# A change to a kernel

A Trainium2 kernel in raw Bass. Each change is traced through the code before it is run; then its result is given, and at the end why.

## The inputs

From the reference program:

~~~python
D_MODEL = 1024
BATCH = 1
SEQ = 1024
DEPTH = 1
DEC_BATCH = 8
DEC_SEQ = 8
PAST_LEN = 1024
PAGE_SIZE = 128
N_MIXERS = 4
GROUP_WIDTH = D_MODEL // N_MIXERS
GROUP_HEADS = 4
HEAD_DIM = GROUP_WIDTH // GROUP_HEADS
HG_DK = HEAD_DIM
HG_DV = HEAD_DIM
GLA_DK = HEAD_DIM // 2
GLA_DV = HEAD_DIM
GLA_GATE_RANK = 16
GLA_GATE_NORM = 16.0
GLA_CHUNK = 32
RW_DECAY_RANK = 32
RW_A_RANK = 32
RW_GATE_RANK = 64
RW_PROJ = 3 * GROUP_WIDTH + RW_DECAY_RANK + RW_A_RANK + RW_GATE_RANK
RW_GN_EPS = 64e-5
SB_BLOCK = 128
SB_BIAS_INIT = -6.0
D_FF = 4 * D_MODEL
RMS_EPS = 1e-6
IN_WIDTHS = (GROUP_WIDTH, GROUP_WIDTH, GROUP_WIDTH, GROUP_WIDTH,
             RW_PROJ,
             GROUP_WIDTH, GROUP_WIDTH, GROUP_WIDTH,
             GROUP_HEADS * GLA_DK, GROUP_HEADS * GLA_DK, GROUP_WIDTH, GLA_GATE_RANK, GROUP_WIDTH)
IN_COLS = sum(IN_WIDTHS)
F32 = jnp.float32
kernel_name = 'hymba_style_hgrn2_rwkv7_stickbreak_gla_step'
~~~

The reference program's inputs, by name, type and shape:

~~~text
x_prompt: float32 [1, 1024, 1024]
x_sample: float32 [8, 8, 1024]
cache_sb_k: float32 [1, 80, 128, 4, 64]
cache_sb_v: float32 [1, 80, 128, 4, 64]
page_table: int32 [8, 8]
state_hgrn: float32 [1, 8, 4, 64, 64]
state_rwkv: float32 [1, 8, 4, 64, 64]
state_rwkv_shift: float32 [1, 8, 896]
state_gla: float32 [1, 8, 4, 32, 64]
norm_mix_pre: float32 [1, 1024]
norm_mix_post: float32 [1, 1024]
norm_ffn_pre: float32 [1, 1024]
norm_ffn_post: float32 [1, 1024]
w_in: float32 [1, 1024, 3472]
w_out: float32 [1, 1024, 1024]
w_up: float32 [1, 1024, 4096]
w_down: float32 [1, 4096, 1024]
hg_lb: float32 [1, 256]
hg_norm: float32 [1, 64]
rw_mu: float32 [1, 896]
rw_w0: float32 [1, 256]
rw_w2: float32 [1, 32, 256]
rw_a0: float32 [1, 256]
rw_a2: float32 [1, 32, 256]
rw_g2: float32 [1, 64, 256]
rw_k_k: float32 [1, 256]
rw_k_a: float32 [1, 256]
rw_r_k: float32 [1, 4, 64]
rw_ln_w: float32 [1, 256]
rw_ln_b: float32 [1, 256]
sb_bias: float32 [1, 4]
gla_a2: float32 [1, 16, 128]
gla_a_b: float32 [1, 128]
gla_norm: float32 [1, 64]
~~~

## The kernel

This version passes the check below. Parts that the changes do not touch are left out, as marked.

~~~python
import itertools
import math
from contextlib import ExitStack
import concourse.bass as bass
from concourse import mybir
F32 = mybir.dt.float32
F32R = mybir.dt.float32r
BF16 = mybir.dt.bfloat16
U32 = mybir.dt.uint32
I32 = mybir.dt.int32
ALU = mybir.AluOpType
ACT = mybir.ActivationFunctionType
# ... lines 13 to 53 left out
def build(nc, A, O):
# ... lines 55 to 57 left out
    with ctx:
        sems = {}
        def S(name):
            if name not in sems:
                sems[name] = ctx.enter_context(nc.semaphore(name))
            return sems[name]
        NWORDS = 53208
        with nc.sbuf_tensor("arena", [P, NWORDS], F32) as arena_tensor:
# ... lines 66 to 166 left out
        def chain(eng, engine):
            def step(ins):
                ins.then_inc(*did(engine))
                eng.wait_ge(*so_far(engine))
# ... lines 171 to 202 left out
        def make_constants(pool):
# ... lines 204 to 208 left out
            for lv, m in enumerate(LEVELS[3:]):
                v = up_mask[:, lv, :].rearrange("p (j h i) -> p j h i", h=2, i=m)[:, :, 1, :]
# ... lines 211 to 216 left out
            for lv, m in enumerate(LEVELS):
# ... lines 218 to 227 left out
                for q in range(2):
                    half = slice(64 * q, 64 * q + 64)
                    step(pool.tensor_tensor(low_half[half, lv, :], mask_tmp[half, half], ident[half, half], ALU.add))
            for q in range(2):
                half = slice(64 * q, 64 * q + 64)
                step(pool.tensor_tensor(up_pair[half, :], up_mask[half, 3, half], ident[half, half], ALU.add))
                for lv in range(3, 7):
                    step(pool.tensor_copy(up_half[half, lv - 3, :], up_mask[half, lv - 3, half]))
# ... lines 236 to 334 left out
        def three(pe, out, w_hi, w_lo, x_hi, x_lo, first, last):
            pe.matmul(out, w_hi, x_hi, start=first, stop=False)
# ... lines 337 to 390 left out
        def project_act(act):
            act.wait_ge(S("hT"), 2 * NT)
            act.wait_ge(S("shiftT"), 1)
            for n, (name, kind, a, tg) in enumerate(JOBS):
# ... lines 395 to 415 left out
                elif name in ("gq", "gk"):
                    dst = (gqT if name == "gq" else gkT)[:, t0:t0 + tw]
                elif name == "ga":
# ... lines 419 to 439 left out
        def stage_landed(eng):
            for slot in range(STAGES):
                eng.wait_ge(S(f"stage{slot}"), 16 * len(range(slot, len(NAT_JOBS), STAGES)))
# ... lines 443 to 475 left out
        def sb_tensor(pe):
# ... lines 477 to 503 left out
            def outputs(n):
                pr, G, kt, q0, w, c0, hg = sb_geometry(n)
                if n == 0:
                    pe.wait_ge(S("sv_in"), 32)
                pe.wait_ge(S("sb_w"), n + 1)
                if kt == 4 * G + 3 and hg >= 2:
                    pe.wait_ge(S("sb_o"), hg - 1)
                for c in range(2):
                    h = 2 * pr + c
                    ins = pe.matmul(ps[64 * c:64 * c + 64, 6 + hg % 2, c0:512], sv_n[:, kt, h * HD:(h + 1) * HD],
                                    sb_w[:, n % 2, c, 0:w], start=(kt == 4 * G + 3), stop=(kt == 0),
                                    skip_group_check=True)
                ins.then_inc(S("sb_pv"), 1)
            for n in range(3):
                scores(n)
            for n in range(SBN):
                exponents(n)
                if n >= 1:
                    outputs(n - 1)
                if n + 3 < SBN:
                    scores(n + 3)
            outputs(SBN - 1)
# ... lines 526 to 628 left out
        def page_rows(eng, name, b, j):
            n = b * NPG + NPG - j
            page = eng.value_load(page_ids[0:1, n:n + 1], min_val=0, max_val=A[name].shape[1] - 1)
# ... lines 632 to 655 left out
        def decode_tensor(pe):
# ... lines 657 to 708 left out
            def outputs(j):
                pe.wait_ge(S("sb_w"), SBN + j + 1)
                if j == 0:
                    for g in range(2):
                        ins = pe.matmul(ps[:, 4, g * GW:(g + 1) * GW], d_w[0:SMP, g * P:(g + 1) * P],
                                        sv_n[0:SMP, NT - 1, :], start=(g == 0), stop=False, skip_group_check=True)
                else:
                    pe.wait_ge(S(f"d_v{j % 2}"), 128 * ((j + 1) // 2))
                    for b in range(NB):
                        rws, c0 = slice(32 * (b % 4), 32 * (b % 4) + 32), b // 4 * GW
                        ins = pe.matmul(ps[rws, 4, c0:c0 + GW], d_w[:, 32 * b:32 * b + 32], v_page[:, j % 2, b, :],
                                        start=False, stop=(j == NPG), skip_group_check=True)
                ins.then_inc(S("sb_pv"), 1)
# ... lines 722 to 724 left out
            for j in range(NPG + 1):
# ... lines 726 to 733 left out
                outputs(j)
# ... lines 735 to 846 left out
        LW = NR + 3 * NT * GW + 3 * 9 * 2 * P
        la_att = at(LW, 2, H, P)
# ... lines 849 to 867 left out
        LT = 2 * NT
# ... lines 869 to 877 left out
        def la_loaded(eng, n):
            slot = n % LA_RING
            eng.wait_ge(S(f"w_in{slot}"), 16 * (len(range(slot, len(W_UNITS), RSLOTS)) + n // LA_RING + 1))
        def la_prompt_tiles(n):
            return sum(not la_tile(j)[4] for j in range(n))
        def la_gate_logits_tensor(pe):
            pe.wait_ge(S("sb_o"), 4)
            for tg, (t0, tw) in enumerate(EG):
                ins = pe.matmul(ps[:, 5 + tg, 0:tw], gla_a2[0:16, :], gaT[0:16, t0:t0 + tw], start=True,
                                stop=True)
            ins.then_inc(S("gla_logit"), 1)
        def la_gate_logits_act(act):
            act.wait_ge(S("gla_logit"), 1)
            act.wait_ge(S("g_kx"), 1)
            for tg, (t0, tw) in enumerate(EG):
                ins = act.activation(la_g(2)[:, t0:t0 + tw], ps[:, 5 + tg, 0:tw], ACT.Identity,
                                     bias=PAR["gla_ab"])
            ins.then_inc(S("gla_x"), 1)
        def la_gate_clip(dve, a):
            if a == 2:
                dve.wait_ge(S("gla_x"), 1)
            x = la_g(2) if a == 2 else hfT[:, a, :]
            dve.tensor_scalar(la_tmp(a), x, -40.0, None, ALU.max).then_inc(S("g_clip"), 1)
        def la_gate_ln(act, a):
            act.wait_ge(S("g_clip"), a + 1)
            act.activation(la_tmp(a), la_tmp(a), ACT.Exp, scale=-1.0).then_inc(*did("act"))
            act.wait_ge(*so_far("act"))
            act.activation(la_tmp(a), la_tmp(a), ACT.Ln, bias=one_col).then_inc(S("g_l"), 1)
        def la_gate_log(dve, a):
            x = la_g(2) if a == 2 else hfT[:, a, :]
            dve.wait_ge(S("g_l"), a + 1)
            dve.scalar_tensor_tensor(la_g(a), la_tmp(a), -1.0, x, ALU.mult, ALU.min).then_inc(*did("dve"))
            dve.wait_ge(*so_far("dve"))
            dve.tensor_tensor_scan(la_b[:, a, :], la_reset, la_g(a), 0.0, ALU.mult, ALU.add)\
                .then_inc(*did("dve"))
            if a < 2:
                dve.tensor_tensor(hfT[:, a, :], la_g(a), hfT[:, a, :], ALU.subtract).then_inc(*did("dve"))
                dve.wait_ge(*so_far("dve"))
                dve.tensor_tensor(la_c[:, a, :], la_b[:, a, :], hfT[:, a, :], ALU.subtract).then_inc(S("g_kx"), 1)
        def la_gate_k(act, a):
            act.wait_ge(S("g_kx"), a + 1)
            act.activation(hfT[:, a, :], hfT[:, a, :], ACT.Exp).then_inc(S("hg_k"), 1)
        def la_gates_vector(dve, j):
            if j == 1:
                dve.memset(la_reset, 1.0).then_inc(*did("dve"))
                dve.wait_ge(*so_far("dve"))
                dve.memset(la_reset[:, 0:T].rearrange("p (i t) -> p i t", t=P)[:, :, 0:1], 0.0)\
                    .then_inc(*did("dve"))
                dve.memset(la_reset[:, T:TOK].rearrange("p (i t) -> p i t", t=NS)[:, :, 0:1], 0.0)\
                    .then_inc(*did("dve"))
            if 2 <= j <= 4:
                la_gate_log(dve, j - 2)
            if 1 <= j <= 3:
                la_gate_clip(dve, j - 1)
        def la_gates_act(act, j):
            if 1 <= j <= 3:
                la_gate_ln(act, j - 1)
            if j == 2:
                la_gate_logits_act(act)
            if 4 <= j <= 5:
                la_gate_k(act, j - 4)
        def la_clear_vector(dve):
            dve.wait_ge(S("sb_z"), SBN + NPG + 1)
            dve.wait_ge(S("sb_pv"), SBN + NPG + 1)
            dve.wait_ge(*so_far("dve"))
            dve.memset(la_att, 0.0).then_inc(S("la_zero"), 1)
            dve.memset(hg_state, 0.0).then_inc(S("la_zero"), 1)
            dve.memset(gla_state, 0.0).then_inc(S("la_zero"), 1)
        def la_load_sync(sp):
            sp.wait_ge(S("d_o"), 4)
            for a in range(2):
                for c in range(2):
                    sp.dma_start(hg_s0[64 * c:64 * c + 64, a, :, :],
                                 A["state_hgrn"][0, :, 2 * a + c, :, :].rearrange("b d e -> d b e"))\
                        .then_inc(S("la_s0"), 16)
            for h in range(H):
                sp.dma_start(gla_s0[32 * h:32 * h + 32, 0, :, :],
                             A["state_gla"][0, :, h, :, :].rearrange("b d e -> d b e")).then_inc(S("la_s0"), 16)
            for n in range(LA_RING, LT):
                sp.wait_ge(S("la_o"), n - LA_RING + 1)
                sp.wait_ge(S("la_gr"), n - LA_RING + 1)
                la_load_tile(sp, n)
        def la_halves(m, t):
# ... lines 961 to 977 stand in the diff
                if half == 1:
                    ins = eng.tensor_tensor(x[:, :, :, 1, :], y[:, :, :, 1, :], mid, ALU.subtract)
                else:
                    ins = eng.tensor_tensor(x[:, :, :, 0, :], mid, y[:, :, :, 0, :], ALU.subtract)
            if half == 0:
                L = NS if smp else P
                blocks = lambda t: t.rearrange("p a (j t) -> p a j t", t=L)
# ... lines 985 to 991 stand in the diff
            act.wait_ge(S("la_xr"), n + 1)
            act.wait_ge(S("la_xl"), n + 1)
            lv0 = la_levels(smp)[0][0]
            for part in (slice(lv0, 7), slice(8, 9)):
                x = la_x[:, n % 3, part, 0:w]
                act.activation(x, x, ACT.Exp, scale=M.gscale)
            if smp:
                if n >= NT:
                    act.wait_ge(S("la_decay"), 1)
                act.activation(la_gl[:, 0:M.nd * NB].rearrange("p (a b) -> p a b", a=M.nd),
                               M.b[:, :, c0 + NS - 1:c0 + r:NS], ACT.Exp, scale=M.gscale)
            act.activation(la_x[:, n % 3, 7, 0:w].rearrange("p (a t) -> p a t", a=M.nd),
                           M.b[:, :, c0:c0 + r], ACT.Exp, scale=M.gscale).then_inc(S("la_exp"), 1)
        def la_times(eng, n, half, done):
            M, i, r, c0, smp = la_tile(n)
            eng.wait_ge(S("la_exp"), n + 1)
            if n == 0:
                eng.wait_ge(S("hg_k"), 2)
            y = (M.q if half == 1 else M.k)[:, :, c0:c0 + r]
            for lv, m in la_levels(smp):
                x = la_halves(m, la_x[:, n % 3, lv, 0:M.nd * r].rearrange("p (a t) -> p a t", a=M.nd))
                ins = eng.tensor_tensor(x[:, :, :, half, :], x[:, :, :, half, :],
                                        la_halves(m, y)[:, :, :, half, :], ALU.mult)
            x = la_x[:, n % 3, 7 if half == 1 else 8, 0:M.nd * r].rearrange("p (a t) -> p a t", a=M.nd)
            eng.tensor_tensor(x, x, y, ALU.mult).then_inc(S(done), 1)
        def la_o(n):
            return ps[:, 5 + 2 * (n % 2), 0:GW]
        def la_keys_ready(pe, n):
            if la_tile(n)[0].folded:
                pe.wait_ge(S("la_exp"), n + 1)
            else:
                pe.wait_ge(S("la_tl"), n - NT + 1)
        def la_bank(g, slot):
            return ps[:, 2 * g:2 * g + 2, 128 * (slot % 4):128 * (slot % 4) + 128].rearrange(
                "p b (s t) -> p b s t", s=2)
        def la_heads(n):
            return la_att[:, n % 2, :, :].rearrange("p (s b) t -> p b s t", b=2)
        def la_scores(pe, n, g):
            M, i, r, c0, smp = la_tile(n)
            for pos in range(2):
                if pos == 1 and not M.folded:
                    ins.then_inc(S("la_rows"), 1)
                    pe.wait_ge(S("la_rows"), sum(2 - la_tile(j)[4] for j in range(NT, n)) + (g if not smp else 0) + 1)
                for slot in range(4 * g, 4 * g + 4):
                    for hh, j in ((0, 0), (1, 1), (0, 1), (1, 0)):
                        h = 2 * pos + hh
                        a, rws = M.head(h)
                        half = slice(64 * j, 64 * j + 64)
                        if 64 * j >= r or slot == 0 and j == 1:
                            continue
                        if slot == 7:
                            lhs, rhs = (t[rws, a, c0:c0 + r][:, half] for t in (M.k, M.q))
                        else:
                            x = la_x[rws, n % 3, slot, a * r:(a + 1) * r]
                            lhs, rhs = x[:, half], x[:, 64:128] if slot == 0 else x[:, half]
                        ins = pe.matmul(la_bank(g, slot)[half, hh, pos, :], lhs, rhs, start=True, stop=True,
                                        skip_group_check=True)
            return ins
        def la_tensor(pe):
            def direct_scores(n):
                if la_tile(n)[4]:
                    return
                pe.wait_ge(S("la_tr"), n + 1)
                la_keys_ready(pe, n)
                if la_prompt_tiles(n):
                    pe.wait_ge(S("la_attX"), la_prompt_tiles(n))
                la_scores(pe, n, 0).then_inc(S("la_sc"), 1)
            def masked_scores(n):
                pe.wait_ge(S("la_tr"), n + 1)
                la_keys_ready(pe, n)
                if n >= 1:
                    pe.wait_ge(S("la_attD"), n)
                la_scores(pe, n, 1).then_inc(S("la_att"), 1)
            def turns(n):
                if n >= 1:
                    pe.wait_ge(S("la_kn"), min(n, LT))
                if n >= 4:
                    pe.wait_ge(S("la_mix"), n - 3)
                if n == NT or n == LT:
                    pe.wait_ge(S("la_snew"), sum(M.nd for M in MIX[:n // NT]))
                if n < LT:
                    M, i, r, c0, smp = la_tile(n)
                    for a in range(M.nd):
                        ins = pe.transpose(ps[0:r, 4, a * P:(a + 1) * P], la_x[:, n % 3, 8, a * r:(a + 1) * r],
                                           ident)
                if n >= 3:
                    r = rows((n - 3) % NT)
                    pe.wait_ge(S("la_on"), n - 2)
                    for a in range(2):
                        ins = pe.transpose(ps[:, 4, GW + a * P:GW + a * P + r],
                                           la_o_n[0:r, (n - 3) % 2, a * P:(a + 1) * P], ident[0:r, 0:r])
                ins.then_inc(S("la_turn"), 1)
            def clear_states(M):
                pe.matmul(ps[:, 6, 0:GW], ident, M.state, start=True, stop=True, skip_group_check=True)
            def outputs(n):
                M, i, r, c0, smp = la_tile(n)
                pe.wait_ge(S("la_attD"), n + 1)
                la_loaded(pe, n)
                if n >= 1:
                    pe.wait_ge(S("la_S"), n)
                if n >= 2:
                    pe.wait_ge(S("la_on"), n - 1)
                o = la_o(n)
                v = la_vg[:, n % LA_RING, 0, :]
                heads = [(h, slice(h * HD, (h + 1) * HD)) for h in range(H)]
                if smp:
                    k = MIX.index(M)
                    pe.wait_ge(S("la_it"), k + 1)
                    for pos in range(2):
                        pe.matmul(o[0:r, pos * P:(pos + 1) * P], la_it[:, pos, :], ident, start=(pos == 0),
                                  stop=False, skip_group_check=True)
                    for h, hc in heads:
                        ins = pe.matmul(o[0:r, hc], la_att[0:r, n % 2, h, 0:r], v[0:r, hc], start=False,
                                        stop=True, skip_group_check=True)
                    ins.then_inc(S("la_o"), 1)
                    pe.wait_ge(S("la_vexp"), k + 1)
                    for h in range(H):
                        a, rws = M.head(h)
                        kc = a * P + rws.start
                        ins = pe.matmul(ps[rws, (4, 6)[a], :], la_kn[0:r, n % 2, kc:kc + M.dk], la_vx[0:r, h, :, :],
                                        start=True, stop=True)
                    ins.then_inc(S("la_bigs"), 1)
                    return
                for a in range(M.nd):
                    w = GW // M.nd
# ... lines 1117 to 1122 stand in the diff
                                        stop=(half.start == 0), skip_group_check=True)
                ins.then_inc(S("la_first"), 1)
                pe.wait_ge(S("la_kn"), n + 1)
                for h, hc in heads:
                    a, rws = M.head(h)
                    pe.matmul(ps[rws, 6, hc], la_kn[:, n % 2, a * P + rws.start:a * P + rws.stop], v[:, hc],
                              start=True, stop=True, skip_group_check=True)
                pe.wait_ge(S("la_first"), la_prompt_tiles(n + 1))
                for h, hc in heads:
                    ins = pe.matmul(o[64:128, hc], la_att[0:64, n % 2, h, 64:128], v[0:64, hc], start=False,
                                    stop=True, skip_group_check=True)
                ins.then_inc(S("la_o"), 1)
            def sample_inter(n):
                M, i, r, c0, smp = la_tile(n)
                pe.wait_ge(S("la_s0"), 16 * 8)
                pe.wait_ge(S("la_S"), n)
                pe.wait_ge(S("la_kn"), n + 1)
                pe.wait_ge(S("la_mix"), n - 2)
                for pos in range(2):
                    for b in range(NB):
                        for hh in range(2):
                            a, rws = M.head(2 * pos + hh)
                            c = a * r + b * NS
                            ins = pe.matmul(ps[64 * hh:64 * hh + 64, (4, 6)[pos], b * NS:(b + 1) * NS],
                                            M.s0[rws, a, b, :], la_x[rws, n % 3, 7, c:c + NS], start=True, stop=True,
                                            skip_group_check=True)
                ins.then_inc(S("la_bigi"), 1)
            pe.wait_ge(S("d_o"), 4)
            pe.wait_ge(S("la_zero"), 3)
            clear_states(HG)
            direct_scores(0)
            masked_scores(0)
            turns(0)
            for n in range(LT):
# ... lines 1157 to 1165 stand in the diff
                if n + 1 < LT:
                    masked_scores(n + 1)
                turns(n + 1)
            turns(LT + 1)
            turns(LT + 2)
        def la_mask(dve, step, n):
            M, i, r, c0, smp = la_tile(n)
            def level(slot):
                return dve.copy_predicated(la_heads(n)[0:r, :, :, 0:64],
                                           up_half[0:r, slot - 3, :].bitcast(U32).unsqueeze(1).unsqueeze(1)
                                           .broadcast_to([r, 2, 2, 64]), la_bank(slot // 4, slot)[0:r])
            if n >= 2:
# ... lines 1178 to 1191 stand in the diff
                dve.nop().then_inc(S("la_S"), 1)
                return
            dve.wait_ge(S("la_o"), n + 1)
            dve.wait_ge(S("la_dl"), la_prompt_tiles(n + 1))
            w = GW // M.nd
            for a in range(M.nd):
                blk = M.state[:, a * w:(a + 1) * w]
                ins = dve.scalar_tensor_tensor(blk, blk, la_dlast[:, n % 2, a:a + 1], ps[:, 6, a * w:(a + 1) * w],
                                               ALU.mult, ALU.add)
            ins.then_inc(S("la_S"), 1)
        def la_normalise(dve, n):
            M, i, r, c0, smp = la_tile(n)
            o = la_o(n)[0:r, :]
            dve.wait_ge(S("la_gr"), n + 1)
            if n >= 2:
                dve.wait_ge(S("la_turn"), n + 2)
            dve.tensor_tensor(la_o_n[0:r, n % 2, :], o, la_gr[0:r, n % 2, :], ALU.mult).then_inc(S("la_on"), 1)
        def la_sample_vector(dve, n):
            M, i, r, c0, smp = la_tile(n)
            k = MIX.index(M)
            dve.wait_ge(S("la_decay"), k + 1)
            dve.wait_ge(S("la_bigs"), k + 1)
            for a in range(M.nd):
                dve.tensor_tensor(M.s0[:, a, :, :], M.s0[:, a, :, :],
                                  ps[:, (4, 6)[a], :].rearrange("p (b e) -> p b e", b=NB), ALU.add)\
                    .then_inc(S("la_snew"), 1)
        def la_vector(dve):
            step = chain(dve, "dve")
            for n in range(2):
# ... lines 1221 to 1239 stand in the diff
                M, i, r, c0, smp = la_tile(n)
                la_loaded(pool, n)
                pool.wait_ge(S("la_rs"), n + 1)
                if n >= 2:
                    pool.wait_ge(S("la_on"), n - 1)
                per_head = lambda t: t.rearrange("p (h e) -> p h e", h=H)
                pool.tensor_tensor(per_head(la_gr[0:r, n % 2, :]), per_head(la_vg[0:r, n % LA_RING, 1, :]),
                                   la_ss[0:r, n % 2, :].unsqueeze(2).broadcast_to([r, H, HD]), ALU.mult)\
                    .then_inc(S("la_gr"), 1)
            def sample_values(n):
                r, k = rows(n % NT), n // NT
                la_loaded(pool, n)
                if k:
                    pool.wait_ge(S("la_bigs"), k)
                pool.tensor_tensor(la_vx[0:r], la_vg[0:r, n % LA_RING, 0, :].rearrange("p (h e) -> p h e", h=H)
                                   .unsqueeze(2).broadcast_to([r, H, NB, HD]),
                                   seqmask[0:r, :].unsqueeze(1).unsqueeze(3).broadcast_to([r, H, NB, HD]), ALU.mult)\
                    .then_inc(S("la_vexp"), 1)
            def sample_decay(n):
                M = la_tile(n)[0]
                pool.wait_ge(S("la_exp"), n + 1)
                pool.wait_ge(S("la_bigi"), n // NT + 1)
                pool.tensor_tensor(M.s0, M.s0, la_gl[:, 0:M.nd * NB].rearrange("p (a b) -> p a b", a=M.nd)
                                   .unsqueeze(3).broadcast_to([P, M.nd, NB, HD]), ALU.mult)\
                    .then_inc(S("la_decay"), 1)
            for n in range(3):
                la_diffs(pool, n, 0, "la_xl")
            for n in range(LT):
                if NT <= n + 2 < LT:
                    la_times(pool, n + 2, 0, "la_tl")
                if n + 3 < LT:
                    la_diffs(pool, n + 3, 0, "la_xl")
                if la_tile(n)[4]:
                    sample_decay(n)
                gates(n)
                if n + 1 < LT and la_tile(n + 1)[4]:
                    sample_values(n + 1)
                if la_tile(n)[1] == NT - 2:
                    M = la_tile(n)[0]
                    pool.wait_ge(S("la_S"), n + 1)
                    for h in range(H):
                        a, rws = M.head(h)
                        pool.dma_start(M.out_p[0, 0, h], M.state[rws, h * HD:(h + 1) * HD])\
                            .then_inc(S("states_out"), 16)
            for M in MIX:
                pool.wait_ge(S("la_snew"), sum(m.nd for m in MIX[:MIX.index(M) + 1]))
                for h in range(H):
                    a, rws = M.head(h)
                    pool.dma_start(M.out_s[0, :, h].rearrange("b d e -> d b e"), M.s0[rws, a, :, :])\
                        .then_inc(S("states_out"), 16)
        def la_act(act):
            def last_decay(n):
                M, i, r, c0, smp = la_tile(n)
                if smp:
                    return
                if n >= 2:
                    act.wait_ge(S("la_S"), n - 1)
                act.activation(la_dlast[:, n % 2, 0:M.nd].unsqueeze(2), M.b[:, :, c0 + r - 1:c0 + r], ACT.Exp,
                               scale=M.gscale).then_inc(S("la_dl"), 1)
            def direct(n):
                M, i, r, c0, smp = la_tile(n)
                if smp:
                    return
                act.wait_ge(S("la_sc"), la_prompt_tiles(n + 1))
                act.wait_ge(S("la_zero"), 3)
                if n >= 2:
                    act.wait_ge(S("la_o"), n - 1)
                act.activation(la_heads(n)[0:64, :, :, 64:128], la_bank(0, 0)[0:64], ACT.Copy)
                for slot, m in ((1, 32), (2, 16)):
                    for s0 in range(0, P, 2 * m):
                        cols = slice(s0 % 64 + m, s0 % 64 + 2 * m)
                        ins = act.activation(la_heads(n)[s0:s0 + m, :, :, cols],
                                             la_bank(0, slot)[s0:s0 + m, :, :, cols], ACT.Copy)
                ins.then_inc(S("la_attA"), 1)
            def keys(n):
                M, i, r, c0, smp = la_tile(n)
                act.wait_ge(S("la_turn"), n + 1)
                if n >= 2:
                    act.wait_ge(S("la_o"), n - 1)
                act.activation(la_kn[0:r, n % 2, 0:M.nd * P], ps[0:r, 4, 0:M.nd * P], ACT.Copy)\
                    .then_inc(S("la_kn"), 1)
            def squares(n):
                M, i, r, c0, smp = la_tile(n)
                act.wait_ge(S("la_o"), n + 1)
                if n >= 2:
                    act.wait_ge(S("la_gr"), n - 1)
                o = la_o(n)[0:r, :]
# ... lines 1327 to 1334 left out
            def mix_out(n):
                M, i, r, c0, smp = la_tile(n)
                act.wait_ge(S("la_turn"), n + 4)
# ... lines 1338 to 1344 left out
            for n in range(LT):
# ... lines 1346 to 1351 left out
                if n + 1 < LT:
                    direct(n + 1)
                squares(n)
                if n + 1 < LT:
# ... lines 1356 to 1358 left out
                if n + 3 < LT:
                    la_exp(act, n + 3)
            mix_out(LT - 2)
            mix_out(LT - 1)
# ... lines 1363 to 1408 left out
        def rw_shift_gpsimd(pool, k):
            ct, part = k // 3, k % 3
            step = chain(pool, "pool")
            d = rw_d[:, 0:PADW - 1]
            if part == 0:
                step(pool.tensor_tensor(d, rwP[:, ct, 0:PADW - 1], rwP[:, ct, 1:PADW], ALU.subtract))
            elif part == 1:
# ... lines 1416 to 1422 left out
        def rw_prep_vector(dve):
            step = chain(dve, "dve")
            dve.wait_ge(S("la_mix"), LT)
# ... lines 1426 to 1455 left out
            for part in (slice(0, RW_FIRST), slice(RW_FIRST, TOK)):
                for a in range(2):
                    step(dve.tensor_tensor(rwAH[:, a, part], rwT1[:, a, part], rwA[:, a, part], ALU.mult))
                    if part.start == 0:
                        dve.wait_ge(S("rw_e"), 4 + a + 1)
                    dve.scalar_tensor_tensor(rwKQ[:, a, part], rwT1[:, a, part], -1.0, rwLW[:, a, part],
                                             ALU.mult, ALU.mult).then_inc(*did("dve"))
                    dve.tensor_tensor(rwAH[:, a, part], rwAH[:, a, part], rwEN[:, a, part], ALU.mult)\
                        .then_inc(*did("dve"))
                    dve.tensor_tensor(rwK[:, a, part], rwK[:, a, part], rwEN[:, a, part], ALU.mult)\
                        .then_inc(*did("dve"))
                    ins = dve.tensor_tensor(rwR[:, a, part], rwR[:, a, part], rwB[:, a, part], ALU.mult)
                    if part.start or a == 0:
                        ins.then_inc(*did("dve"))
                if part.start == 0:
# ... lines 1471 to 1479 left out
        def rw_prep_act(act):
            act.wait_ge(S("rw_xs"), 1 + RWT)
            act.wait_ge(S("la_mix"), LT)
# ... lines 1483 to 1488 left out
            for q in range(18):
# ... lines 1490 to 1498 left out
                elif kind == 1:
# ... lines 1500 to 1526 left out
        def rw_prep_tensor(pe):
            pe.wait_ge(S("la_mix"), LT)
# ... lines 1529 to 1533 left out
            for q in range(30):
# ... lines 1535 to 1538 left out
                elif kind == 1:
                    pe.wait_ge(S("rw_gate"), q - 5)
                    lhs, rhs = w2all[32:64, a * P:(a + 1) * P], rwX[32:64, t0:t0 + tw]
                elif kind == 2:
# ... lines 1543 to 1545 left out
                elif kind == 3:
# ... lines 1547 to 1561 left out
        def rw_gpsimd(pool):
            pool.wait_ge(S("la_mix"), LT)
# ... lines 1564 to 1601 left out
            for item in RW_ITEMS:
# ... lines 1603 to 1630 left out
                elif kind == "inter":
# ... lines 1632 to 1637 left out
                elif kind == "join_b" and item[2] == 1:
# ... lines 1639 to 1660 left out
        def rw_schedule():
            items = []
            pairs = [(0, 1), (2, 3), (4, 5), (6, 7), (NT - 1,)]
            for p, pair in enumerate(pairs):
# ... lines 1665 to 1668 left out
                for lv in range(6, -1, -1) if len(pair) == 2 else (6, 5, 4):
                    items += [("join_a", n, lv) for n in pair]
                    items += [fill.pop(0)] if fill else []
                    items += [("join_b", n, lv) for n in pair if lv != 6]
# ... lines 1673 to 1691 left out
        def rw_tensor(pe):
            for item in RW_ITEMS:
# ... lines 1694 to 1730 left out
                elif kind == "inter":
# ... lines 1732 to 1742 left out
                elif kind == "keep":
# ... lines 1744 to 1749 left out
                elif kind == "snew":
# ... lines 1751 to 1761 left out
                elif kind == "fin":
# ... lines 1763 to 1767 left out
                elif kind == "join_a":
                    lv = item[2]
                    if lv == 6:
                        pe.wait_ge(S("rw_nat"), min(NT, (n // 2) * 2 + 2))
                        pe.wait_ge(S("rw_mats"), min(NT, (n // 2) * 2 + 2))
                    elif lv == 5:
                        pe.wait_ge(S("rw_t1"), rw_upto("join_a", n, 6))
                    else:
                        pe.wait_ge(S("rw_xx"), rw_upto("join_b", n, lv + 1))
                    for h in range(H):
                        hc = slice(h * 64, h * 64 + 64)
                        if lv == 0:
# ... lines 1780 to 1782 left out
                        for q in range(r // 64):
                            blk = slice(64 * q, 64 * q + 64)
                            x = ident[blk, blk] if lv == 6 else (rw_t if lv == 5 else rw_x)[blk, e, h, :]
# ... lines 1786 to 1788 left out
                elif kind == "join_b":
                    lv = item[2]
                    pe.wait_ge(S("rw_t1"), rw_upto("join_a", n, lv))
                    if lv == 5:
                        pe.wait_ge(S("rw_pair"), n + 1)
                    for h in range(H):
                        hc = slice(h * 64, h * 64 + 64)
                        if lv == 0:
# ... lines 1797 to 1799 left out
                        if lv != rw_last_level(n):
                            for q in range(1 if lv == 1 else r // 64):
# ... lines 1802 to 1809 left out
                elif kind == "rhs":
# ... lines 1811 to 1830 left out
                elif kind == "solve":
# ... lines 1832 to 1841 left out
                elif kind == "out":
# ... lines 1843 to 1867 left out
                elif kind == "turn":
# ... lines 1869 to 1874 left out
        def rw_vector(dve):
            step = chain(dve, "dve")
            dve.wait_ge(S("rw_m0"), 9)
            for item in RW_ITEMS:
# ... lines 1879 to 1882 left out
                if kind == "front":
                    smp = n == NT - 1
                    if n >= 4:
                        dve.wait_ge(S("rw_c3"), n - 3)
                    if smp:
# ... lines 1888 to 1891 left out
                    for ty in range(4):
                        mask = ((upper8 if smp else upper) if ty < 2 else (upper8_eq if smp else upper_eq))
# ... lines 1894 to 1897 left out
                elif kind == "join_a":
                    lv = item[2]
                    dve.wait_ge(S("rw_ja"), rw_upto("join_a", n, lv))
                    heads = lambda t: t[:, 0:GW].rearrange("p (h t) -> p h t", h=H)
                    if lv == 0:
                        dve.tensor_copy(rw_t[64:128, e, :, :], heads(ps[64:128, 3 * e, :])).then_inc(S("rw_t1"), 1)
                    else:
                        dve.tensor_tensor(rw_t[0:r, e, :, :], heads(ps[0:r, 3 * e, :]),
                                          low_half[0:r, lv, :].unsqueeze(1).broadcast_to([r, H, 64]), ALU.mult)\
                            .then_inc(S("rw_t1"), 1)
                elif kind == "out":
# ... lines 1909 to 1918 left out
                elif kind == "turn":
# ... lines 1920 to 1954 left out
        def rw_act(act):
# ... lines 1956 to 1959 left out
            for item in RW_ITEMS:
# ... lines 1961 to 1974 left out
                elif kind == "inter":
# ... lines 1976 to 1978 left out
                elif kind == "snew":
# ... lines 1980 to 1983 left out
                elif kind == "fin":
                    act.wait_ge(S("rw_sn"), 3)
                    act.activation(rw_stmp, ps[:, 3, 0:GW], ACT.Copy).then_inc(S("rw_fin_s"), 1)
                elif kind == "join_b":
                    lv = item[2]
                    act.wait_ge(S("rw_jb"), rw_upto("join_b", n, lv))
                    heads = lambda t: t[:, 0:GW].rearrange("p (h t) -> p h t", h=H)
                    if lv == 0:
# ... lines 1992 to 1994 left out
                    if lv != rw_last_level(n):
                        rx = 64 if lv == 1 else r
# ... lines 1997 to 1999 left out
                elif kind == "rhs":
# ... lines 2001 to 2004 left out
                elif kind == "solve":
# ... lines 2006 to 2010 left out
                elif kind == "out":
                    rw_act_norm(act, n, r)
                elif kind == "turn":
# ... lines 2014 to 2049 left out
        W_LOADS = [len(range(g, len(W_UNITS), RSLOTS)) + len(range(g, LT, LA_RING)) for g in range(RSLOTS)]
        def mlp_out_sync(sp):
# ... lines 2052 to 2054 left out
            for k0, k1, c0, done in ((0, KD // 2, 0, "w_in2"), (KD // 2, KD, 0, "w_out_b"), (0, KD, 512, "w_out")):
                sp.dma_start(w_out[:, k0:k1, c0:c0 + 512],
                             A["w_out"][0].rearrange("(k p) c -> p k c", p=P)[:, k0:k1, c0:c0 + 512])\
                    .then_inc(S(done), 16)
# ... lines 2059 to 2169 left out
        def mlp_tensor(pe):
            def chunk(c, first):
                for q, (ft, tg) in enumerate(UP_TILES):
# ... lines 2173 to 2175 left out
                    if not first or q >= 2:
# ... lines 2177 to 2182 left out
                for pos, i in enumerate(DN_ORDER):
# ... lines 2184 to 2187 left out
                    if not first or pos >= 3:
# ... lines 2189 to 2213 left out
        def mlp_act(act):
# ... lines 2215 to 2217 left out
            def chunk(c, first):
                if not first:
# ... lines 2220 to 2222 left out
                if not first:
# ... lines 2224 to 2226 left out
                for q, (ft, tg) in enumerate(UP_TILES):
                    t0, tw = EG[tg]
                    act.wait_ge(S("up_ps"), c * NUP + (q + 1))
                    if not first or q >= 2:
# ... lines 2231 to 2398 left out
~~~

## The check

Each version is built for the chip and then run in the instruction-level simulator with its race detector on. The run must end, and the outputs must be finite and agree with the reference within bounds. A version can fail by a data race, a semaphore race, a deadlock, NaN or inf, wrong values, a read of memory that it has not written, or a refusal by the build. The simulator fills memory that was never written with NaN and refuses most reads of bytes that still belong to an earlier tile.

## Change 1, to the kernel above

~~~diff
--- before.py
+++ after.py
@@ -961,17 +961,19 @@
             return t.rearrange("p a (j h i) -> p a j h i", h=2, i=m)
         def la_levels(smp):
             return [(lv, m) for lv, m in enumerate(LEVELS) if not smp or m < NS]
-        def la_diffs(eng, n, half, done):
+        def la_diffs(eng, n, half, done, part=None):
             M, i, r, c0, smp = la_tile(n)
             b = M.b[:, :, c0:c0 + r]
             own_side = b if half == 1 else M.kb[:, :, c0:c0 + r]
             if n < 2:
                 eng.wait_ge(S("g_kx"), 2)
-            else:
+            elif part != 1:
                 eng.wait_ge(S("la_zero"), 3)
-            if n >= 3:
+            if n >= 3 and part != 1:
                 eng.wait_ge(S("la_o"), n - 2)
-            for lv, m in la_levels(smp):
+            levels = la_levels(smp)
+            first = (len(levels) + 1) // 2
+            for lv, m in {None: levels, 0: levels[:first], 1: levels[first:]}[part]:
                 v, y, x = (la_halves(m, t) for t in (b, own_side, la_x[:, n % 3, lv, 0:M.nd * r].rearrange(
                     "p (a t) -> p a t", a=M.nd)))
                 mid = v[:, :, :, 0, m - 1:m].broadcast_to([P, M.nd, r // (2 * m), m])
@@ -985,7 +987,8 @@
                 last = blocks(b)[:, :, :, L - 1:L].broadcast_to([P, M.nd, r // L, L])
                 ins = eng.tensor_tensor(blocks(la_x[:, n % 3, 8, 0:M.nd * r].rearrange("p (a t) -> p a t", a=M.nd)),
                                         last, blocks(own_side), ALU.subtract)
-            ins.then_inc(S(done), 1)
+            if part != 0:
+                ins.then_inc(S(done), 1)
         def la_exp(act, n):
             M, i, r, c0, smp = la_tile(n)
             w = M.nd * r
@@ -1117,6 +1120,7 @@
                     pe.matmul(o[:, a * w:(a + 1) * w], la_x[:, n % 3, 7, a * r:(a + 1) * r],
                               M.state[:, a * w:(a + 1) * w], start=(a == 0), stop=False, skip_group_check=True)
                 pe.wait_ge(S("la_attA"), la_prompt_tiles(n + 1))
+                pe.wait_ge(S("la_attX"), la_prompt_tiles(n + 1))
                 for h, hc in heads:
                     for half in (slice(0, 64), slice(64, 128)):
                         ins = pe.matmul(o[half, hc], la_att[half, n % 2, h, 0:64], v[half, hc], start=False,
@@ -1157,9 +1161,9 @@
                 M, i, r, c0, smp = la_tile(n)
                 if smp:
                     sample_inter(n)
+                outputs(n)
                 if n + 1 < LT:
                     direct_scores(n + 1)
-                outputs(n)
                 if smp and n + 1 < LT:
                     pe.wait_ge(S("la_snew"), HG.nd)
                     clear_states(GL)
@@ -1178,14 +1182,14 @@
                 dve.wait_ge(S("la_o"), n - 1)
             if smp:
                 step(dve.memset(la_att[0:r, n % 2, :, 0:64], 0.0))
-            else:
-                dve.wait_ge(S("la_attA"), la_prompt_tiles(n + 1))
-                level(3).then_inc(S("la_attX"), 1)
-                dve.wait_ge(S("la_attX"), la_prompt_tiles(n + 1))
             dve.wait_ge(S("la_att"), n + 1)
             for slot in range(4, 7):
                 step(level(slot))
             level(7).then_inc(S("la_attD"), 1)
+            if not smp:
+                dve.wait_ge(S("la_attA"), la_prompt_tiles(n + 1))
+                dve.wait_ge(S("la_attD"), n + 1)
+                level(3).then_inc(S("la_attX"), 1)
         def la_state(dve, n):
             M, i, r, c0, smp = la_tile(n)
             if smp:
@@ -1221,19 +1225,20 @@
                 la_diffs(dve, n, 1, "la_xr")
             la_clear_vector(dve)
             la_diffs(dve, 2, 1, "la_xr")
-            for n in range(2):
-                la_times(dve, n, 1, "la_tr")
+            la_times(dve, 0, 1, "la_tr")
             for n in range(LT):
                 la_mask(dve, step, n)
-                if n + 2 < LT:
-                    la_times(dve, n + 2, 1, "la_tr")
+                if n + 1 < LT:
+                    la_times(dve, n + 1, 1, "la_tr")
+                if 1 <= n and n + 2 < LT:
+                    la_diffs(dve, n + 2, 1, "la_xr", 1)
+                if n >= 1:
+                    la_normalise(dve, n - 1)
                 if la_tile(n)[4]:
                     la_sample_vector(dve, n)
+                la_state(dve, n)
                 if n + 3 < LT:
-                    la_diffs(dve, n + 3, 1, "la_xr")
-                la_state(dve, n)
-                if n >= 1:
-                    la_normalise(dve, n - 1)
+                    la_diffs(dve, n + 3, 1, "la_xr", 0)
             la_normalise(dve, LT - 1)
         def la_gpsimd(pool):
             def gates(n):
~~~

### Trace

1. The diff, hunk by hunk.
- `la_diffs` gains `part`. Part 0 does the first half of the levels with the `la_zero` and `la_o` waits and no increment. Part 1 does the rest with no waits and the increment. The buffer is `la_x[:, n % 3, lv]`.
- `outputs` gains `pe.wait_ge(S("la_attX"), la_prompt_tiles(n + 1))`.
- The PE loop: `outputs(n)` moves before `direct_scores(n + 1)` (banks 0, 1).
- `la_mask`: `level(3)` and its `la_attA` wait move after slots 4 to 7. A `la_attD` wait is added before `level(3)`.
- `la_vector`: `la_times` runs one tile ahead instead of two, the diffs are split, and `la_normalise(n - 1)` moves before `la_state(n)`.

2. Sizes. T = 1024 and P = 128 give eight prompt tiles plus one sample tile, so NT = 9 and LT = 18. Tiles 8 and 17 are samples. This fits the calls `la_tile(n)[4]` and `MIX[:n // NT]`.

3. Is either part of `la_diffs` empty, leaving `ins` unset? Prompt tiles have seven levels, since `la_exp` slices up to 7, so the split is 4 and 3. For samples `m < NS` with NS = 8 leaves 4, 2, 1, which split 2 and 1. Pool passes `part=None` and takes all levels. `ins` is set wherever it is used.

4. Does part 1 lose a needed wait? Part 0 of tile 3 runs at DVE trip 0 and waits `la_o >= 1`. Part 1 runs at trip 1 on the same strictly in-order queue, behind that wait. Middle: tile 9 has part 0 at trip 6 and part 1 at trip 7. Last: tile 17 has trips 14 and 15. The `la_xr` count is 3 after the prologue and becomes tile + 1 at each part 1, so the increments match `la_exp`. The wait is inherited.

5. Can the later `la_xr` cause a cycle? ACT trip n ends with `la_exp(n + 3)`, which needs `la_xr >= n + 4`, raised in DVE trip n+1. That trip first does `la_mask(n + 1)`, which needs `la_att >= n + 2` (PE trip n) and `la_attA` from `direct(n + 1)`, earlier in ACT trip n. It then does `la_times(n + 2)`, which needs `la_exp >= n + 3`, signalled at the end of ACT trip n-1. For n = 0 the value 3 has to come from ACT code before the loop, which is not printed. No cycle appears on the printed lines.

6. Does `outputs(n)` before `direct_scores(n + 1)` block? `outputs(n)` needs `la_attD`, `la_attA` and `la_attX` for tile n, `la_S >= n` (DVE trip n-1), `la_on >= n - 1` (normalise of n-2, trip n-1) and `la_kn >= n + 1`. None of these needs `direct_scores(n + 1)`. At n = 8 it also needs `la_it`, whose ACT producer is in left-out lines. If that stood after `direct(9)` there would be a cycle, but the position is not shown and nothing is concluded from it.

7. Moved `la_normalise(n - 1)`: it waits `la_gr >= n` (pool `gates(n - 1)`) and, from tile 2, `la_turn >= n + 1`, which is `turns(n)` in PE trip n-1. It no longer follows `la_o >= n + 1`, but its source `la_o(n - 1)` is bank 5 or 7, the opposite one to `outputs(n)`. `la_gr` needs `la_rs >= n`, whose producer is left out. The pool gates still order the read after the squares.

8. PSUM banks 0 and 1: `direct_scores(n + 1)` waits `la_attX >= la_prompt_tiles(n + 1)`. `level(3)` reads these banks only after `la_attA`, so ACT and DVE are ordered, and PE follows both. Slots 4 to 7 read banks 2 and 3, guarded by `la_att` and `la_attD`. No bank conflict follows.

9. Now `la_att` itself. The removed block held `dve.wait_ge(S("la_attA"), la_prompt_tiles(n + 1))` before every level. The new code begins with `la_o >= n - 1`, then `la_att >= n + 1`, then `step(level(slot))` for 4, 5, 6 and `level(7)`. Each level writes `la_heads(n)[0:r, :, :, 0:64]`, that is all 128 partitions and columns 0 to 63 of slot n % 2.

10. ACT `direct(n)` writes the same slot. Slot 1, m = 32, writes partitions 0 to 31, columns 32 to 63, and partitions 64 to 95, columns 32 to 63. Slot 2, m = 16, writes for instance partitions 0 to 15, columns 16 to 31. These rectangles lie inside the DVE output pattern.

11. Does anything else order them? `la_att` comes from `masked_scores(n)`, which waits `la_tr`, the keys and `la_attD >= n`; none is signalled after `direct(n)`. `direct_scores(n)` precedes it on PE, but that only releases ACT through `la_sc`. DVE's latest ACT evidence is `la_exp >= n + 1` from `la_times(n)`, which is at least one ACT trip before `direct(n)`. For GL, `la_tl` rests on the same `la_exp`. `la_kn >= n + 1` would prove it, but that is awaited only in `outputs(n)`. So for tile 1, ACT can be copying slots 1 and 2 while DVE runs slots 4 to 7. The `la_attA` wait now sits after `level(7)`.

12. Do the predicates make the writes disjoint? The masks suggest that the selected elements differ, so values may survive. Yet the access patterns overlap. The code already places a `step` wait between levels 4, 5 and 6 on one engine, though their masks select different elements, which treats the whole output pattern as accessed. The Trainium skill does not say that an unselected element is left untouched on the write port.

13. The added `la_attX` wait in `outputs` covers `level(3)`, and `la_attA` covers ACT, so PE reads are protected. Only the ACT write against the DVE write stays open.

14. Weighing: the diffs split, the reordering and the banks close on printed lines, apart from the unseen `la_it` producer and the other left-out ACT lines. The unordered writes to `la_att[n % 2]` arise on every prompt tile. The forecast is a data race between `direct(n)` and levels 4 to 7; the remaining doubt is whether the detector credits the predicate.

Verdict before the run: it fails with a data race (chance of passing: 14 in 100).

### Result

The version failed with a data race.

~~~text
RaceCondition: Single-core race (core 0)
WRITE(arena) without proper synchronization with prior op WRITE(arena) which is Activation instruction #357, but this WRITE is only synchronized with Activation instructions through #349.
Prior Instruction I-1967 : ACT Activation out=[dt.float32@arena_set+45431:[[53208, 32], [128, 2], [256, 2], [1, 32]]] in=[dt.float32@ps_set+160:[[4096, 32], [512, 2], [64, 2], [1, 32]], 0, 1, 0] func=ActivationFunctionType.Copy 
Current Instruction I-13853 : DVE CopyPredicated wait:S[la_att]>=1 out=[dt.float32@arena_set+45399:[[53208, 128], [128, 2], [256, 2], [1, 64]]] in=[dt.uint32@arena_set+1508:[[53208, 128], [0, 2], [0, 2], [1, 64]], dt.float32@ps_set+1024:[[4096, 128], [512, 2], [1, 128]]]  update:S[dve_own]++1
~~~

## Trying a fix

Steps 9 to 11 found this fault. The message ties it to `la_att>=1`, hence tile 0: Activation #357 writes from 45431, 32 columns into the `CopyPredicated` output at 45399, whose input is slot 4. `la_attA` must precede slots 4 to 7; `level(3)` can stay last.

~~~diff
--- before.py
+++ after.py
@@ -1184,9 +1184,10 @@
                 step(dve.memset(la_att[0:r, n % 2, :, 0:64], 0.0))
             dve.wait_ge(S("la_att"), n + 1)
+            if not smp:
+                dve.wait_ge(S("la_attA"), la_prompt_tiles(n + 1))
             for slot in range(4, 7):
                 step(level(slot))
             level(7).then_inc(S("la_attD"), 1)
             if not smp:
-                dve.wait_ge(S("la_attA"), la_prompt_tiles(n + 1))
                 dve.wait_ge(S("la_attD"), n + 1)
                 level(3).then_inc(S("la_attX"), 1)
~~~

Every DVE level now follows all `direct(n)` copies. The earlier wait should close no cycle: `direct(n)` needs `direct_scores(n)`, which precedes `masked_scores(n)` on PE and needs only the previous tile's `la_attX`. No count changes, and `level(3)` still follows `la_attD`. The main doubt is the unprinted `la_it` producer: if it stood after `direct(9)` on ACT, the reordered PE loop would deadlock at tile 8. A pass is more likely. Chance of passing: 81 in 100.

The patched version passed the check.

The run confirms that `la_attA` before slots 4 to 7 ends the race, and it shows no deadlock at tile 8; the patched version was not run on a chip. This cures the fault. It gives up the overlap of those levels with `direct(n)`, while `level(3)` stays last. In the forecast "needs only the previous tile's `la_attX`" is false: `direct_scores(n)` also waits for `la_tr` and the keys.

## Why change 1 failed

The rule comes from the message: the checker counts the whole output pattern of `CopyPredicated` as written, so every level needs an order against ACT's copies into that slot. Before the change, the `else:` branch gave it: the `la_attA` wait stood ahead of `level(3)`, and so ahead of slots 4 to 7. The masks probably select other elements than the copies fill, so harm on a chip stays unclear (not run).

The trace in hindsight. Steps 9 to 11 decided it. The message shows the race at tile 0, where step 11 says "So for tile 1".

Step 11 is false in "DVE's latest ACT evidence is `la_exp >= n + 1`" for later tiles. In trip n - 1, part 0 of `la_diffs` for tile n + 2, where there is one, waits for `la_o >= n`, and PE had waited for `la_kn >= n` before it raised that count. For a prompt tile n - 1, `la_state(n - 1)` has also waited for `la_dl` and `la_o`. For tile 0 neither of these waits exists; the latest evidence there comes through PE's wait for `d_o >= 4` ahead of `masked_scores(0)`, which does not reach `direct(0)` either.

Step 14's "arise on every prompt tile" therefore rests on left-out lines, such as the place of `last_decay` in ACT's loop; the message shows tile 0 alone. "`la_kn >= n + 1` would prove it" rests on them too, since it takes `keys(n)` to follow `direct(n)` on ACT. Step 11 is also false in "awaited only in `outputs(n)`": `turns(n + 1)` and, for a sample, `sample_inter(n)` wait for `la_kn >= n + 1` too. PE runs both after `masked_scores(n)`, so the conclusion does not change.

The doubt of step 12 is settled for the checker: it does not credit the predicate. The `la_it` doubt of step 6 is settled as well: the patched version keeps `outputs(n)` before `direct_scores(n + 1)` and ran to the end. Step 6's "None of these needs `direct_scores(n + 1)`" rested on left-out lines as well: had `keys(n)` stood after `direct(n + 1)` on ACT, the wait for `la_kn >= n + 1` would have closed a cycle. The same run rules that out. No second fault showed.

To carry over. When a wait is moved down together with the one instruction it seems to serve, list every later read and write in the old order that it also protected. A predicated copy counts in this checker with its whole output pattern, whatever the mask selects.
